# A change to a kernel

A Trainium2 kernel in Tile for eight cores. Each change is traced through the code before it is run; then its result is given, and at the end why.

## The inputs

From the reference program:

~~~python
D_MODEL = 1024
BATCH = 1
SEQ = 256
DEPTH = 2
CTX_LEN = 256
GRID_W = 64
N_MIXERS = 2
N_HEADS = 8
HEAD_DIM = 64
V_DIM = 2 * HEAD_DIM
QK_WIDTH = N_HEADS * 2 * HEAD_DIM
V_WIDTH = N_HEADS * V_DIM
ROPE_THETA = 10000.0
ROPE_PAIRS = HEAD_DIM // 4
N_FOURIER_GROUPS = 4
FOURIER_GROUP = D_MODEL // N_FOURIER_GROUPS
D_FF = 2816
N_MOD = 9
Q_BLOCK = 128
EPS = 1e-6
N_ATTN_LAYERS = (DEPTH + N_MIXERS - 1) // N_MIXERS
N_FOURIER_LAYERS = DEPTH // N_MIXERS
kernel_name = "hybrid_diffattn_fnet_macaron_dit_block"
_drawn_inputs = setup_float32
def setup_float32(seed: int = 0) -> dict:
    key = jax.random.key(0)
    ks = jax.random.split(key, 24)
    nrm = jax.random.normal
    f32 = jnp.float32
    NA, NF = N_ATTN_LAYERS, N_FOURIER_LAYERS
    return {
        "x": nrm(ks[0], (BATCH, SEQ, D_MODEL), f32),
        "c": nrm(ks[1], (BATCH, D_MODEL), f32),
        "ctx": nrm(ks[2], (BATCH, CTX_LEN, D_MODEL), f32),
        "c_ctx": nrm(ks[3], (D_MODEL,), f32),
        "norm_g": 1.0 + 0.05 * nrm(ks[4], (DEPTH, 3, D_MODEL), f32),
        "w_mod": 0.5 * nrm(ks[5], (DEPTH, D_MODEL, N_MOD * D_MODEL), f32) * D_MODEL ** -0.5,
        "b_mod": 0.01 * nrm(ks[6], (DEPTH, N_MOD * D_MODEL), f32),
        "ffn1_w_gu": nrm(ks[7], (DEPTH, D_MODEL, 2 * D_FF), f32) * D_MODEL ** -0.5,
        "ffn1_w_d": nrm(ks[8], (DEPTH, D_FF, D_MODEL), f32) * D_FF ** -0.5,
        "ffn2_w_gu": nrm(ks[9], (DEPTH, D_MODEL, 2 * D_FF), f32) * D_MODEL ** -0.5,
        "ffn2_w_d": nrm(ks[10], (DEPTH, D_FF, D_MODEL), f32) * D_FF ** -0.5,
        "attn_w_qkv": nrm(ks[11], (NA, D_MODEL, 2 * QK_WIDTH + V_WIDTH), f32) * D_MODEL ** -0.5,
        "attn_w_o": nrm(ks[12], (NA, V_WIDTH, D_MODEL), f32) * V_WIDTH ** -0.5,
        "attn_q_g": 1.0 + 0.05 * nrm(ks[13], (NA, HEAD_DIM), f32),
        "attn_k_g": 1.0 + 0.05 * nrm(ks[14], (NA, HEAD_DIM), f32),
        "attn_lam_q1": 0.1 * nrm(ks[15], (NA, HEAD_DIM), f32),
        "attn_lam_k1": 0.1 * nrm(ks[16], (NA, HEAD_DIM), f32),
        "attn_lam_q2": 0.1 * nrm(ks[17], (NA, HEAD_DIM), f32),
        "attn_lam_k2": 0.1 * nrm(ks[18], (NA, HEAD_DIM), f32),
        "attn_sub_g": 1.0 + 0.05 * nrm(ks[19], (NA, V_DIM), f32),
        "fourier_w": nrm(ks[20], (NF, D_MODEL, D_MODEL), f32) * D_MODEL ** -0.5,
    }
def setup_float32(seed=0):
    import zlib
    import numpy as np
    out = dict(_drawn_inputs(seed))
    spreads = {}
    factors = {'norm_g': 2.694,
     'b_mod': 3.318,
     'attn_q_g': 8.0,
     'attn_k_g': 8.0,
     'attn_lam_q1': 6.559,
     'attn_lam_k1': 8.0,
     'attn_lam_q2': 6.974,
     'attn_lam_k2': 8.0,
     'attn_sub_g': 4.837}
    for name, (base, spread) in spreads.items():
        noise = np.random.default_rng([zlib.crc32(name.encode()), seed]).standard_normal(out[name].shape)
        drawn = base * np.exp(spread * noise) if base else spread * noise
        out[name] = __import__('jax').numpy.asarray(drawn.astype(out[name].dtype))
    for name, factor in factors.items():
        out[name] = (out[name] * factor).astype(out[name].dtype)
    return out
def setup_inputs():
    return {k: jnp.asarray(v).astype(jnp.bfloat16) for k, v in setup_float32(0).items()}
~~~

## The kernel

This version passes the check below.

~~~python
import math
import numpy as np
import ml_dtypes
import concourse.bass as bass
from concourse import mybir
A8 = ("core_a", "core_b", "hbm")
ALU = mybir.AluOpType
AF = mybir.ActivationFunctionType
AX = mybir.AxisListType
F32, F16, BF, I32 = mybir.dt.float32, mybir.dt.float16, mybir.dt.bfloat16, mybir.dt.int32
GRP = [list(range(8))]
FF = 352
MT = ((0, 128), (128, 128), (256, 96))
def input_shard_spec():
    return {
        "c": (None, A8),
        "c_ctx": (A8,),
        "w_mod": (None, A8, None),
        "ffn1_w_d": (None, A8, None),
        "ffn2_w_d": (None, A8, None),
        "attn_w_o": (None, A8, None),
        "fourier_w": (None, None, A8),
    }
def _consts():
    n = np.arange(256)
    ang = 2 * np.pi * np.outer(n, n) / 256
    C = (np.cos(ang) / 16).reshape(2, 128, 256).transpose(1, 0, 2).reshape(128, 512)
    S = (np.sin(ang) / 16).reshape(2, 128, 256).transpose(1, 0, 2).reshape(128, 512)
    ident = np.eye(128)
    perm = np.zeros((128, 128))
    for p in range(128):
        perm[p ^ 16, p] = 1.0
    k16 = np.concatenate([ident, perm, C, S, -S], axis=1).astype(np.float16)
    blk = np.kron(np.eye(2), np.ones((64, 64))) / 64
    kbf = np.concatenate([ident, blk, np.full((128, 128), 1 / 1024), np.full((128, 128), 1 / 128)], axis=1)
    kbf = kbf.astype(ml_dtypes.bfloat16)
    rows = np.repeat(np.arange(4, dtype=np.float32), 64)
    cols = np.tile(np.arange(64, dtype=np.float32), 4)
    inv = (10000.0 ** (-(np.arange(16, dtype=np.float32) / 16))).astype(np.float32)
    a = np.concatenate([rows[:, None] * inv, cols[:, None] * inv], axis=-1).reshape(256, 2, 16)
    cos, sin = np.cos(a), np.sin(a)
    ct = np.zeros((128, 256), np.float32)
    st = np.zeros((128, 256), np.float32)
    for p in range(128):
        ax, hh, i = (p // 32) % 2, (p // 16) % 2, p % 16
        ct[p] = cos[:, ax, i]
        st[p] = sin[:, ax, i] * (-1.0 if hh == 0 else 1.0)
    kf = np.concatenate([ct, st], axis=1).astype(np.float32)
    return k16, kbf, kf
def kernel(tc, ins, outs):
    nc = tc.nc
    V, S, P, T, Y = nc.vector, nc.scalar, nc.gpsimd, nc.tensor, nc.sync
    ET = mybir.EngineType
    NOSYNC = mybir.DependencyInfo(mybir.DependencyClass.NoSync, mybir.DependencyReason.DATA)
    SYNC = mybir.DependencyInfo(mybir.DependencyClass.Sync, mybir.DependencyReason.DATA)
    c16, cbf, cf = _consts()
    d16, dbf, dfl = nc.inline_tensor(c16, name="k16"), nc.inline_tensor(cbf, name="kbf"), nc.inline_tensor(cf, name="kfl")
    pid = Y.partition_id()
    with tc.sbuf_pool(name="sb", bufs=1) as sb, tc.sbuf_pool(name="wk", bufs=2) as wk, tc.psum_pool(name="ps", bufs=1) as ps, tc.manual_schedule(engines={ET.PE, ET.Activation, ET.DVE, ET.SP, ET.Pool}):
        def bank(tag, bufs, dt=F32):
            return ps.tile([128, 512] if dt == F32 else [128, 1024], dt, tag=tag, bufs=bufs, name=tag)
        def gu_bank(dt=F32):
            return bank("gu", 3, dt)
        def dn_bank(dt=F32):
            return bank("dn", 3, dt)
        def sm_bank(dt=F32):
            return bank("sm", 2, dt)
        MW = {"m0": 32, "m1": 64, "m2": 24, "m3": 72}
        order = "m0 m1 p0 p1 h0 r0 p0 h1 r1 p1 m2 h0 r0 h1 r1 p0 p1 h0 h1 r0 m3 r1 p0 h0 r0 p1 h1 p0 r1 h0 r0 p1 h1 r1 f h0 h1 r0 r1 p0 o0 p1 o1".split()
        loads = []
        paced = [False]
        def ld(out, in_, after=None):
            i = Y.dma_start(out=out, in_=in_)
            if paced[0]:
                tc.add_manual_dep(i.ins, loads[-2].ins.name, SYNC, reason="pace")
            if after is not None:
                tc.add_manual_dep(i.ins, after.ins.name, SYNC, reason="pace")
            loads.append(i)
            return i
        craw = sb.tile([128, 2], BF, name="craw")
        wm0 = sb.tile([128, 9216], BF, tag="wm", name="wm0")
        k16 = sb.tile([128, 1792], F16, name="k16s")
        kbf = sb.tile([128, 512], BF, name="kbfs")
        kfl = sb.tile([128, 512], F32, name="kfls")
        id16, perm16 = k16[:, 0:128], k16[:, 128:256]
        idbf, blk64, on1024, on128 = kbf[:, 0:128], kbf[:, 128:256], kbf[:, 256:384], kbf[:, 384:512]
        xt = [wk.tile([128, 1024], BF, tag="rv", bufs=4, name=f"xt{g}") for g in range(4)]
        xo = sb.tile([64, 1024], BF, name="xo")
        bm = sb.tile([72, 2, 128], BF, name="bm")
        ng = sb.tile([48, 128], BF, name="ng")
        tok = [ins["ctx"][0][0:128, :], ins["ctx"][0][128:256, :], ins["x"][0][0:128, :], ins["x"][0][128:256, :]]
        wgu, wd = {}, {}
        def ld_gu(l, f, parts=1):
            w = sb.tile([128, 8, 2, FF], BF, name=f"wgu{l}{f}")
            wgu[l, f] = w
            n = 8 // parts
            out = []
            for j in range(2):
                src = ins[f"ffn{f}_w_gu"][l][:, bass.ds(pid * FF + j * 2816, FF)].rearrange("(k p) f -> p k f", p=128)
                for q in range(parts):
                    out.append(lambda o=w[:, q * n:(q + 1) * n, j, :], s=src[:, q * n:(q + 1) * n, :], **kw: ld(o, s, **kw))
            return out
        def ld_d(l, f):
            w = sb.tile([128, 3, 1024], BF, name=f"wd{l}{f}")
            ld(w[:, 0:2, :], ins[f"ffn{f}_w_d"][l][0:256, :].rearrange("(k p) f -> p k f", p=128))
            ld(w[0:96, 2, :], ins[f"ffn{f}_w_d"][l][256:352, :])
            wd[l, f] = w
        S.dma_start(out=craw[:, 0:1], in_=ins["c"][0].rearrange("(p o) -> p o", o=1))
        S.dma_start(out=craw[:, 1:2], in_=ins["c_ctx"].rearrange("(p o) -> p o", o=1))
        ld(xt[0][:], tok[0])
        ld(k16[:, 0:256], d16[:, 0:256])
        ld(wm0[:, 0:2048], ins["w_mod"][0][:, 0:2048])
        ld(kbf[:], dbf[:, :])
        ld(ng[:], ins["norm_g"].rearrange("l j (a p) -> (l j a) p", p=128))
        ld(bm[:], ins["b_mod"].rearrange("l (b p) -> b l p", p=128))
        ld(xt[1][:], tok[1])
        gu01 = ld_gu(0, 1, 2)
        gu01[0]()
        eps = sb.tile([128, 1], F32, name="eps")
        V.memset(eps[:], 1e-6)
        mhalf = sb.tile([128, 1], F32, name="mhalf")
        V.memset(mhalf[:], -0.5)
        ones1 = sb.tile([1, 128], F32, name="ones1")
        V.memset(ones1[:], 1.0)
        wz = sb.tile([128, 128], F16, name="wz")
        V.memset(wz[:], 0.0)
        def warm(n, tile):
            for _ in range(n):
                T.matmul(tile[:, 0:128], lhsT=wz[:], rhs=wz[:], start=True, stop=True)
        def rsqrt(out, v, w, name):
            t = wk.tile([128, w], F32, tag=f"rs_t{w}", name=name + "t")
            u = wk.tile([128, w], F32, tag=f"rs_u{w}", name=name + "u")
            V.tensor_scalar(out.bitcast(I32), v.bitcast(I32), -0.5, float(0x5F1FFFF9), ALU.mult, ALU.add)
            yield
            V.tensor_tensor(t[:], out, out, ALU.mult)
            yield
            V.scalar_tensor_tensor(u[:], t[:], -0.703952253, v, ALU.mult, ALU.mult)
            yield
            V.scalar_tensor_tensor(out, u[:], 0.703952253 * 2.38924456, out, ALU.add, ALU.mult)
            yield
            V.tensor_tensor(t[:], out, out, ALU.mult)
            yield
            V.scalar_tensor_tensor(u[:], t[:], -0.5, v, ALU.mult, ALU.mult)
            yield
            V.scalar_tensor_tensor(out, u[:], 1.5, out, ALU.add, ALU.mult)
        def run(*gens):
            gens = list(gens)
            while gens:
                for g in list(gens):
                    if next(g, StopIteration) is StopIteration:
                        gens.remove(g)
        def late(g, n):
            for _ in range(n):
                yield
            yield from g
        opened = []
        def out_tile(kind):
            c = kind[0]
            if c == "p":
                return wk.tile([128, 8, 128], F16, tag="rv", bufs=4, name="rv")
            if c == "h":
                return wk.tile([128, 8, 8, 16], F16, tag="hall", bufs=4, name="hall")
            if c == "r":
                return wk.tile([128, 8, 16], F32, tag="rb", bufs=4, name="rb")
            if c == "m":
                return sb.tile([128, 8, MW[kind]], F32, name="mr" + kind)
            if c == "f":
                return sb.tile([128, 8, 2, 16], F16, name="fr")
            return wk.tile([128, 1024], BF, tag="xr", name="oall")
        def view(kind, t):
            if kind[0] == "h":
                return t[:].rearrange("p r a t -> p r (a t)")
            if kind[0] == "f":
                return t[:].rearrange("p a h t -> p a (h t)")
            return t[:]
        def open_next():
            if not order or opened:
                return
            kind = order.pop(0)
            t = out_tile(kind)
            o = view(kind, t)
            cm = tc.collective(replica_groups=GRP, shared_outs=[o], sems=1, stream=kind)
            opened.append((kind, t, o, cm, cm.__enter__()))
        def exchange(kind, in_):
            open_next()
            k2, t, o, cm, cc = opened.pop()
            assert k2 == kind, (k2, kind)
            c = kind[0]
            pat = dict(rearrange="R p S f -> S p R f") if c in "pf" else dict(repeat="R p f -> S (R p) f" if c == "o" else "R p f -> S p R f")
            inc = cc.remote_dma_broadcast_einops(o, in_, remote_sem=cc.sems[0], **pat)
            cc.wait_inc(cc.sems[0], inc, acquire=[o])
            cm.__exit__(None, None, None)
            open_next()
            return t
        wms = [wm0]
        cs = sb.tile([128, 2], F16, name="cs")
        S.activation(cs[:], craw[:], AF.Silu)
        cop = {}
        def mods_partial(l, b0, b1, nv, name, stream):
            n = b1 - b0
            pm = sm_bank()
            for b in range(b0, b1):
                T.matmul(pm[:, (b - b0) * nv:(b - b0 + 1) * nv], lhsT=wms[l][:, b * 128:(b + 1) * 128], rhs=cs[:, 0:nv], start=True, stop=True)
            mine = sb.tile([128, n * nv], F32, name=name + "p")
            cop[name] = V.tensor_copy(mine[:], pm[:, 0:n * nv])
            return exchange(stream, mine[:])
        bt = sb.tile([128, 2, 72], F32, name="bt")
        gt = sb.tile([128, 2, 3, 8], F32, name="gt")
        md = {(0, 0): sb.tile([128, 9, 8], F32, name="md00"), (0, 1): sb.tile([128, 9, 8], F32, name="md01"), (1, 0): sb.tile([128, 9, 8], F32, name="md10")}
        md16 = {}
        coef = {}
        def mods_finish(l, every, b0, b1, nv):
            n = b1 - b0
            tot = sb.tile([128, n * nv], F32, name=f"mt{l}{b0}")
            V.tensor_reduce(tot[:], every[:].rearrange("p r f -> p f r"), AX.X, ALU.add)
            for v in reversed(range(nv)):
                V.tensor_tensor(md[l, v][:].rearrange("p k a -> p (k a)")[:, b0:b1], tot[:].rearrange("p (n v) -> p n v", v=nv)[:, :, v], bt[:, l, b0:b1], ALU.add)
        def mod_ab(l, v, j):
            a = sb.tile([128, 8], F32, name=f"ca{l}{v}{j}")
            V.scalar_tensor_tensor(a[:], md[l, v][:, 3 * j + 1, :], 1.0, gt[:, l, j, :], ALU.add, ALU.mult)
            coef[l, v, j] = (a, md[l, v][:, 3 * j, :])
        def mod_b16(l, j, vs):
            t = sb.tile([128, 8, len(vs)], F16, name=f"sh{l}{j}")
            for i, v in enumerate(vs):
                V.tensor_scalar(t[:, :, i], md[l, v][:, 3 * j, :], 16.0 if (l, j) == (1, 1) else 1.0, None, ALU.mult)
            md16[l, j] = t
        def mod_gate(l, v, j):
            if j == 1:
                coef[l, v, "g", j] = md[l, v][:, 5, :]
            else:
                g = sb.tile([128, 8], F32, name=f"cg{l}{v}{j}")
                V.tensor_scalar(g[:], md[l, v][:, 3 * j + 2, :], 8.0, None, ALU.mult)
                coef[l, v, "g", j] = g[:]
        ss = [sb.tile([128, 1], F32, name=f"ss{g}") for g in range(4)]
        r0 = [sb.tile([128, 1], F32, name=f"r0{g}") for g in range(4)]
        xT = {}
        def stat(g, eng):
            junk = wk.tile([128, 1024], F16, tag="junk", name="junk")
            if eng is S:
                S.activation(junk[:], xt[g][:], AF.Square, scale=1 / 32, accum_out=ss[g][:])
            else:
                V.scalar_tensor_tensor(junk[:], xt[g][:], 1 / 1024, xt[g][:], ALU.mult, ALU.mult, accum_out=ss[g][:])
            if g == 0:
                V.tensor_scalar(ss[g][:], ss[g][:], 1e-6, None, ALU.add)
                run(rsqrt(r0[g][:], ss[g][:], 1, "r0n"))
            else:
                P.tensor_scalar(ss[g][:], ss[g][:], 1e-6, None, ALU.add)
                P.tensor_tensor(r0[g][:], ss[g][:], mhalf[:], ALU.pow)
        def xnorm(g, split=False):
            xr = wk.tile([128, 1024], F16, tag="xr", name="xr")
            V.tensor_scalar(xr[:], xt[g][:], r0[g][:], None, ALU.mult)
            pxs = [dn_bank(F16), dn_bank(F16)] if split else [dn_bank(F16)] * 2
            for a in range(8):
                T.transpose(pxs[a // 4][:, a * 128:(a + 1) * 128], xr[:, a * 128:(a + 1) * 128], id16)
            xT[g] = pxs
        h0 = [wk.tile([128, 8, 8, 16], F16, tag="hall", bufs=4, name=f"h0{g}").rearrange("p r a t -> p (r a t)").rearrange("p (a q) -> p a q", a=8) for g in range(4)]
        def h0_evac(g, eng):
            a_, b_ = coef[0, 1 if g < 2 else 0, 0]
            for a in KO:
                src = xT[g][a // 4][:, a * 128:(a + 1) * 128]
                if eng is V or (eng is None and a < 4):
                    V.tensor_scalar(h0[g][:, a, :], src, a_[:, a:a + 1], b_[:, a:a + 1], ALU.mult, ALU.add)
                else:
                    S.activation(h0[g][:, a, :], src, AF.Identity, bias=b_[:, a:a + 1], scale=a_[:, a:a + 1])
        KO = (0, 4, 1, 5, 2, 6, 3, 7)
        wp = gu_bank()
        warm(30, wp)
        stat(0, V)
        m00 = mods_partial(0, 0, 16, 2, "m00", "m0")
        xnorm(0, True)
        pb = sm_bank(BF)
        T.transpose(pb[:, 144:192], ng[:], idbf[0:48, 0:48])
        for l in range(2):
            T.transpose(pb[:, l * 72:(l + 1) * 72], bm[:, l, :], idbf[0:72, 0:72])
        V.tensor_copy(gt[:].rearrange("p l j a -> p (l j a)"), pb[:, 144:192])
        V.tensor_copy(bt[:].rearrange("p l b -> p (l b)"), pb[:, 0:144])
        stat(1, S)
        gu01[1](after=cop["m00"])
        gu01[2]()
        gu01[3]()
        ld(xt[2][:], tok[2])
        ld(wm0[:, 2048:4096], ins["w_mod"][0][:, 2048:4096])
        ld(wm0[:, 4096:6144], ins["w_mod"][0][:, 4096:6144])
        ld(xt[3][:], tok[3])
        ld_d(0, 1)
        for g in range(4):
            ld(xo[g * 16:(g + 1) * 16, :], (ins["ctx"][0] if g < 2 else ins["x"][0])[bass.ds(pid * 16 + (g % 2) * 128, 16), :])
        wq = sb.tile([128, 8, 3, 128], BF, name="wq")
        def loads_2(after):
          for j in (1, 2, 0):
            ld(wq[:, :, j, :], ins["attn_w_qkv"][0][:, bass.ds(pid * 128 + j * 1024, 128)].rearrange("(k p) f -> p k f", p=128), after=after if j == 1 else None)
          for j_, nm in enumerate(("attn_q_g", "attn_k_g")):
            for hf in range(2):
                Y.dma_start(out=qkg[hf * 64:(hf + 1) * 64, j_:j_ + 1], in_=ins[nm][0].rearrange("(p o) -> p o", o=1))
          ld(kfl[:], dfl[:, :])
          ld(wm0[:, 6144:9216], ins["w_mod"][0][:, 6144:9216])
          Y.dma_start(out=sg[:], in_=ins["attn_sub_g"][0].rearrange("(p o) -> p o", o=1))
          for j_, nm in enumerate(("attn_lam_q1", "attn_lam_k1", "attn_lam_q2", "attn_lam_k2")):
            Y.dma_start(out=lamv[:, j_, :], in_=ins[nm][:, :])
          ld(wo[:], ins["attn_w_o"][0])
          paced[0] = True
        qkg = sb.tile([128, 2], BF, name="qkg")
        sg = sb.tile([128, 1], BF, name="sg")
        lamv = sb.tile([1, 4, 64], BF, name="lamv")
        wo = sb.tile([128, 1024], BF, name="wo")
        def late_loads(after):
            gu = ld_gu(0, 2, 2)
            gu[0](after=after)
            for i in gu[1:]:
                i()
            ld_d(0, 2)
            ld(k16[:, 256:1792], d16[:, 256:1792])
            ld(wf[:], ins["fourier_w"][0].rearrange("(g k p) f -> p g k f", g=4, p=128))
            wm1 = sb.tile([128, 9216], BF, tag="wm", name="wm1")
            wms.append(wm1)
            for j in range(6):
                ld(wm1[:, j * 1536:(j + 1) * 1536], ins["w_mod"][1][:, j * 1536:(j + 1) * 1536])
            for i in ld_gu(1, 1, 2):
                i()
            ld_d(1, 1)
            for i in ld_gu(1, 2, 2):
                i()
            ld_d(1, 2)
        wf = sb.tile([128, 4, 2, 128], BF, name="wf")
        warm(20, wp)
        mods_finish(0, m00, 0, 16, 2)
        mod_ab(0, 1, 0)
        h0_evac(0, None)
        xnorm(1)
        mod_ab(0, 0, 0)
        h0_evac(1, V)
        def gu_tile(act, mi, rhs, l, f, rb=None):
            m0, mw = MT[mi]
            pg = gu_bank()
            for j in range(2):
                for i, k in enumerate(KO):
                    T.matmul(pg[0:mw, j * 128:(j + 1) * 128], lhsT=wgu[l, f][:, k, j, m0:m0 + mw], rhs=rhs(k), start=(i == 0), stop=(i == 7))
            sl = wk.tile([128, 128], F32, tag="sl", bufs=3, name="sl")
            if rb is None:
                S.activation(sl[0:mw, :], pg[0:mw, 0:128], AF.Silu)
                V.scalar_tensor_tensor(act[0:mw, mi, :], pg[0:mw, 128:256], 0.0625, sl[0:mw, :], ALU.mult, ALU.mult)
            else:
                r, bg = rb
                gr = wk.tile([128, 2, 128], F32, tag="gr", bufs=3, name="gr")
                V.tensor_tensor(gr[0:mw, 0, :], pg[0:mw, 0:128], r[0:mw], ALU.mult)
                S.activation(sl[0:mw, :], gr[0:mw, 0, :], AF.Silu, bias=bg[0:mw, mi:mi + 1])
                V.scalar_tensor_tensor(gr[0:mw, 1, :], pg[0:mw, 128:256], 0.0625, r[0:mw], ALU.mult, ALU.mult)
                return lambda: V.scalar_tensor_tensor(act[0:mw, mi, :], gr[0:mw, 1, :], bg[0:mw, 3 + mi:4 + mi], sl[0:mw, :], ALU.add, ALU.mult)
        def ffn_gu(rhs, l, f, rb=None, between=()):
            act = wk.tile([128, 3, 128], F16, tag="act", bufs=3, name="act")
            between = list(between)
            pend = None
            for mi in range(3):
                p2 = gu_tile(act, mi, rhs, l, f, rb)
                if pend is not None:
                    pend()
                pend = p2
                if between:
                    b = between.pop(0)
                    if b is not None:
                        b()
            if pend is not None:
                pend()
            return act
        def ffn_bias(l, f, j):
            pm = sm_bank()
            for jj in range(2):
                for mi, (m0, mw) in enumerate(MT):
                    c = jj * 3 + mi
                    for k in range(8):
                        T.matmul(pm[0:mw, c:c + 1], lhsT=wgu[l, f][:, k, jj, m0:m0 + mw], rhs=md16[l, j][:, k, :], start=(k == 0), stop=(k == 7))
            t = sb.tile([128, 6], F32, name=f"gb{l}{f}")
            for c0, c1, mw in ((0, 2, 128), (2, 3, 96), (3, 5, 128), (5, 6, 96)):
                V.tensor_scalar(t[0:mw, c0:c1], pm[0:mw, c0:c1], 1.0 if c0 < 3 else 0.0625, None, ALU.mult)
            return t
        def down(act, w, kts, gate, stream, mid=None):
            part = wk.tile([128, 8, 8, 16], F16, tag="part", bufs=3, name="part")
            pds = [dn_bank(), dn_bank()]
            n = len(kts)
            early = [(h, i) for h in range(2) for i in range(n - 1)]
            for h, i in early + [(0, n - 1), (1, n - 1)]:
                mi, mw = kts[i]
                if i == n - 1 and h == 0 and mid is not None:
                    mid()
                for q in range(4):
                    T.matmul(pds[h][:, q * 128:(q + 1) * 128], lhsT=w(mi, mw, h * 4 + q), rhs=act(mi, mw), start=(i == 0 and q == 0), stop=(i == n - 1 and q == 3))
            for a in range(4):
                S.activation(part[:, :, a, :], pds[0][:, a * 128:(a + 1) * 128].rearrange("p (s t) -> p s t", s=8), AF.Identity, scale=gate[:, a:a + 1])
            V.tensor_tensor(part[:].rearrange("p s a t -> p a s t")[:, 4:8], pds[1][:].rearrange("p (a s t) -> p a s t", a=4, s=8), gate[:, 4:8, None, None].to_broadcast([128, 4, 8, 16]), ALU.mult)
            return exchange("p" + stream, part[:].rearrange("p s a t -> p s (a t)"))
        def ffn_down(act, l, f, gate, stream, mid=None):
            return down(lambda mi, mw: act[0:mw, mi, :], lambda mi, mw, a: wd[l, f][0:mw, mi, a * 128:(a + 1) * 128], [(i, m[1]) for i, m in enumerate(MT)], gate, stream, mid)
        def resid_sum(rv, xr):
            psu = sm_bank()
            for r in range(8):
                T.matmul(psu[:, 0:128], lhsT=id16, rhs=rv[:, r, :], start=(r == 0), stop=(r == 7))
            return V.tensor_tensor(xr[:].rearrange("p a t -> p (a t)"), xr[:].rearrange("p a t -> p (a t)"), psu[:, 0:128], ALU.add)
        def norm_send(xr, a_, stream):
            xa = wk.tile([128, 8, 16], F16, tag="xa", bufs=3, name="xa")
            V.tensor_tensor(xa[:], xr[:], a_[:, :, None].to_broadcast([128, 8, 16]), ALU.mult)
            sq = wk.tile([128, 8, 16], BF, tag="sq", bufs=3, name="sq")
            S.activation(sq[:], xr[:], AF.Square)
            h = exchange("h" + stream, xa[:].rearrange("p a t -> p (a t)"))
            return h, sq
        def norm_rms(sq, stream, out, lnexp):
            pm = sm_bank()
            for a in range(8):
                T.matmul(pm[:, 0:16], lhsT=on1024, rhs=sq[:, a, :], start=(a == 0), stop=(a == 7))
            rr = wk.tile([128, 16], F32, tag="rr", bufs=3, name="rr")
            if lnexp:
                S.activation(rr[:], pm[:, 0:16], AF.Ln, bias=eps[:])
                last["rr"] = S.activation(rr[:], rr[:], AF.Exp, scale=-0.5)
                rb = exchange("r" + stream, rr[:])
                out.append(rb[:].rearrange("p r t -> p (r t)"))
                return
            yield
            vv = wk.tile([128, 16], F32, tag="vv", bufs=3, name="vv")
            V.tensor_scalar(vv[:], pm[:, 0:16], 1e-6, None, ALU.add)
            yield from rsqrt(rr[:], vv[:], 16, "nr")
            rb = exchange("r" + stream, rr[:])
            out.append(rb[:].rearrange("p r t -> p (r t)"))
        st = ("0", "1")
        acts = [None] * 4
        hA, rA, sqs = [None] * 4, [None] * 4, [None] * 4
        def n1(g, j, l=0):
            v = 1 if g < 2 else 0
            resid_sum(rvs[g], xres[g])
            hA[g], sqs[g] = norm_send(xres[g], coef[l, v, j][0], st[g % 2])
        last = {}
        def n2g(g):
            o = []
            yield from norm_rms(sqs[g], st[g % 2], o, False)
            rA[g] = o[0]
        def n2(g, lnexp=False):
            o = []
            run(norm_rms(sqs[g], st[g % 2], o, lnexp))
            rA[g] = o[0]
        rvs = [None] * 4
        xres = []
        def own_rows():
            po = sm_bank(BF)
            for a in range(8):
                T.transpose(po[:, a * 64:(a + 1) * 64], xo[:, a * 128:(a + 1) * 128], idbf[0:64, 0:64])
            for g in range(4):
                t = sb.tile([128, 8, 16], F32, name=f"xres{g}")
                V.tensor_copy(t[:], po[:, 0:512].rearrange("p (a q) -> p a q", a=8)[:, :, g * 16:(g + 1) * 16])
                xres.append(t)
        mm = {}
        def m01_send():
            mm["01"] = mods_partial(0, 16, 48, 2, "m01", "m1")
        stat(2, S)
        acts[0] = ffn_gu(lambda k: h0[0][:, k, :], 0, 1)
        xnorm(2)
        acts[1] = ffn_gu(lambda k: h0[1][:, k, :], 0, 1, between=(lambda: (h0_evac(2, V), m01_send(), loads_2(cop["m01"])), lambda: stat(3, S), None))
        xnorm(3)
        acts[2] = ffn_gu(lambda k: h0[2][:, k, :], 0, 1, between=(lambda: h0_evac(3, S), None, own_rows))
        mods_finish(0, mm["01"], 16, 48, 2)
        for v in (1, 0):
            mod_gate(0, v, 0)
            mod_ab(0, v, 1)
        mod_gate(0, 0, 1)
        mod_b16(0, 1, (0, 1))
        rvs[0] = ffn_down(acts[0], 0, 1, coef[0, 1, "g", 0], st[0])
        acts[3] = ffn_gu(lambda k: h0[3][:, k, :], 0, 1)
        S.preload_act_table_set("natural_log_exp_and_others")
        rvs[1] = ffn_down(acts[1], 0, 1, coef[0, 1, "g", 0], st[1])
        n1(0, 1)
        gf = sb.tile([128, 2, 2], F32, name="gf")
        qkg16 = sb.tile([128, 2], F16, name="qkg16")
        V.tensor_copy(qkg16[:], qkg[:])
        pgx = sm_bank()
        T.matmul(pgx[:, 0:2], lhsT=id16, rhs=qkg16[:], start=True, stop=True)
        T.matmul(pgx[:, 2:4], lhsT=perm16, rhs=qkg16[:], start=True, stop=True)
        V.tensor_copy(gf[:].rearrange("p s j -> p (s j)"), pgx[:, 0:4])
        V.tensor_scalar(gf[:, :, 0], gf[:, :, 0], 0.125, None, ALU.mult)
        ctab = sb.tile([128, 2, 2, 256], F32, name="ctab")
        for s in range(2):
            for j in range(2):
                V.tensor_scalar(ctab[:, s, j, :], kfl[:, s * 256:(s + 1) * 256], gf[:, s, j:j + 1], None, ALU.mult)
        rvs[2] = ffn_down(acts[2], 0, 1, coef[0, 0, "g", 0], st[0], lambda: n2(0, True))
        n1(1, 1)
        rvs[3] = ffn_down(acts[3], 0, 1, coef[0, 0, "g", 0], st[1], lambda: n2(1, True))
        m02 = mods_partial(0, 48, 72, 1, "m02", "m2")
        gb = {}
        qb_ = sb.tile([128, 3, 2], F32, name="qkvb")
        pm = sm_bank()
        for j in range(3):
            for k in range(8):
                T.matmul(pm[:, j * 2:j * 2 + 2], lhsT=wq[:, k, j, :], rhs=md16[0, 1][:, k, :], start=(k == 0), stop=(k == 7))
        V.tensor_copy(qb_[:].rearrange("p j v -> p (j v)"), pm[:, 0:6])
        lp = sb.tile([1, 2, 64], F32, name="lp")
        V.tensor_tensor(lp[:], lamv[:, 0::2, :], lamv[:, 1::2, :], ALU.mult)
        ls = sb.tile([1, 2], F32, name="ls")
        V.tensor_reduce(ls[:], lp[:], AX.X, ALU.add)
        le = sb.tile([1, 2], F32, name="le")
        S.activation(le[:], ls[:], AF.Exp)
        nl = sb.tile([1, 1], F32, name="nl")
        V.scalar_tensor_tensor(nl[:], le[:, 1:2], -0.2, le[:, 0:1], ALU.add, ALU.subtract)
        sgs = sb.tile([128, 1], F32, name="sgs")
        V.tensor_scalar(sgs[:], sg[:], 0.8, None, ALU.mult)
        qk = sb.tile([128, 2, 256], F16, name="qk")
        kc = sb.tile([128, 256], F16, name="kc")
        vtok = sb.tile([128, 4, 128], F16, name="vtok")
        def proj(g):
            pk = dn_bank()
            js = (1, 2) if g < 2 else (0, 1, 2)
            for j in js:
                for k in range(8):
                    T.matmul(pk[:, j * 128:(j + 1) * 128], lhsT=wq[:, k, j, :], rhs=hA[g][:, :, k, :], start=(k == 0), stop=(k == 7))
            return pk
        def qkv(g, pk):
            v = 1 if g < 2 else 0
            n0 = 1 if g < 2 else 0
            nn = 2 - n0
            t0 = (g % 2) * 128
            W = nn * 128
            raw = wk.tile([128, 3, 128], F32, tag="raw", name="raw")
            V.tensor_tensor(raw[:, n0:3, :], pk[:, n0 * 128:384].rearrange("p (j t) -> p j t", t=128), rA[g][:, None, :].to_broadcast([128, 3 - n0, 128]), ALU.mult)
            yield
            r16 = wk.tile([128, 2, 128], F16, tag="r16", name="r16")
            sq = wk.tile([128, 2, 128], BF, tag="hsq", name="hsq")
            for j in range(n0, 2):
                S.activation(sq[:, j, :], raw[:, j, :], AF.Square, bias=qb_[:, j, v:v + 1])
            V.tensor_tensor(r16[:, n0:2, :], raw[:, n0:2, :], qb_[:, n0:2, v:v + 1].to_broadcast([128, nn, 128]), ALU.add)
            if g >= 2:
                psw = gu_bank()
                T.matmul(psw[:, 0:256], lhsT=perm16, rhs=r16[:].rearrange("p j t -> p (j t)"), start=True, stop=True)
            pm = sm_bank()
            T.matmul(pm[:, 0:W], lhsT=blk64, rhs=sq[:, n0:2, :].rearrange("p j t -> p (j t)"), start=True, stop=True)
            yield
            r = wk.tile([128, 2, 128], F32, tag="hr", name="hr")
            rf = r[:, n0:2, :].rearrange("p j t -> p (j t)")
            S.activation(rf, pm[:, 0:W], AF.Ln, bias=eps[:])
            S.activation(rf, rf, AF.Exp, scale=-0.5)
            if g >= 2:
                m1 = wk.tile([128, 2, 128], F32, tag="m1", name="m1")
                m2 = wk.tile([128, 2, 128], F32, tag="m2", name="m2")
                V.tensor_tensor(m1[:], r16[:], ctab[:, 0, :, t0:t0 + 128], ALU.mult)
                V.tensor_tensor(m2[:], psw[:, 0:256].rearrange("p (j t) -> p j t", j=2), ctab[:, 1, :, t0:t0 + 128], ALU.mult)
                V.tensor_tensor(m1[:], m1[:], m2[:], ALU.add)
                V.tensor_tensor(qk[:, :, t0:t0 + 128], m1[:], r[:], ALU.mult)
            else:
                V.scalar_tensor_tensor(kc[:, t0:t0 + 128], r16[:, 1, :], gf[:, 0, 1:2], r[:, 1, :], ALU.mult, ALU.mult)
            yield
            vT = wk.tile([128, 128], F16, tag="vT", name="vT")
            S.activation(vT[:], raw[:, 2, :], AF.Identity, bias=qb_[:, 2, v:v + 1])
            pv = sm_bank(F16)
            T.transpose(pv[:, 0:128], vT[:], id16)
            S.copy(vtok[:, g, :], pv[:, 0:128])
        n1(2, 1)
        pks = [proj(0)]
        n2(2, True)
        n1(3, 1)
        pks.append(proj(1))
        n2(3, True)
        late_loads(last["rr"])
        pks.append(proj(2))
        run(qkv(0, pks[0]), late(qkv(1, pks[1]), 1))
        pks.append(proj(3))
        run(qkv(2, pks[2]), late(qkv(3, pks[3]), 1))
        pnl = sm_bank()
        T.matmul(pnl[:, 0:1], lhsT=ones1[:], rhs=nl[:], start=True, stop=True)
        nlam = sb.tile([128, 1], F32, name="nlam")
        V.tensor_copy(nlam[:], pnl[:, 0:1])
        es, rz = {}, {}
        def scores(qb, c):
            pS = gu_bank()
            q_ = qk[c * 64:(c + 1) * 64, 0, qb * 128:(qb + 1) * 128]
            T.matmul(pS[:, 0:256], lhsT=q_, rhs=kc[c * 64:(c + 1) * 64, :], start=True, stop=True)
            T.matmul(pS[:, 256:512], lhsT=q_, rhs=qk[c * 64:(c + 1) * 64, 1, :], start=True, stop=True)
            nm = wk.tile([128, 1], F32, tag="nm", bufs=4, name="nm")
            V.tensor_reduce(nm[:], pS[:], AX.X, ALU.max, negate=True)
            yield
            e = wk.tile([128, 512], F16, tag="e", bufs=4, name="e")
            z = wk.tile([128, 1], F32, tag="z", bufs=4, name="z")
            S.activation(e[:], pS[:], AF.Exp, bias=nm[:], accum_out=z[:])
            yield
            r = wk.tile([128, 1], F32, tag="rz", bufs=4, name="rz")
            V.reciprocal(r[:], z[:])
            if c == 1:
                V.tensor_tensor(r[:], r[:], nlam[:], ALU.mult)
                V.tensor_scalar(e[:], e[:], r[:], None, ALU.mult)
            es[qb, c], rz[qb, c] = e, r
        on = {}
        def attend(qb):
            am = wk.tile([128, 512], F16, tag="am", name="am")
            V.scalar_tensor_tensor(am[:], es[qb, 0][:], rz[qb, 0][:], es[qb, 1][:], ALU.mult, ALU.add)
            yield
            pT = sm_bank(F16)
            for kb in range(4):
                T.transpose(pT[:, kb * 128:(kb + 1) * 128], am[:, kb * 128:(kb + 1) * 128], id16)
            aT = wk.tile([128, 512], F16, tag="aT", name="aT")
            if qb == 0:
                S.copy(aT[:], pT[:, 0:512])
            else:
                V.tensor_copy(aT[:], pT[:, 0:512])
            yield
            pO = dn_bank()
            for kb in range(4):
                T.matmul(pO[:, 0:128], lhsT=vtok[:, kb, :], rhs=aT[:, kb * 128:(kb + 1) * 128], start=(kb == 0), stop=(kb == 3))
            osq = wk.tile([128, 128], BF, tag="osq", name="osq")
            S.activation(osq[:], pO[:, 0:128], AF.Square)
            yield
            pm = sm_bank()
            T.matmul(pm[:, 0:128], lhsT=on128, rhs=osq[:], start=True, stop=True)
            ro = wk.tile([128, 128], F32, tag="ro", name="ro")
            S.activation(ro[:], pm[:, 0:128], AF.Ln, bias=eps[:])
            S.activation(ro[:], ro[:], AF.Exp, scale=-0.5)
            yield
            t = wk.tile([128, 128], F16, tag="on", name="on")
            V.scalar_tensor_tensor(t[:], pO[:, 0:128], sgs[:], ro[:], ALU.mult, ALU.mult)
            on[qb] = t
            rvs[2 + qb] = down(lambda mi, mw: on[qb][:], lambda mi, mw, a: wo[:, a * 128:(a + 1) * 128], [(0, 128)], coef[0, 0, "g", 1], st[qb])
        def both(a, b, c):
            run(a, b)
            yield
            yield from c
        run(scores(0, 0), late(scores(0, 1), 0), late(scores(1, 0), 1), late(scores(1, 1), 1))
        run(attend(0), attend(1))
        mods_finish(0, m02, 48, 72, 1)
        mod_ab(0, 0, 2)
        mod_gate(0, 0, 2)
        mod_b16(0, 2, (0,))
        gb[0, 2] = ffn_bias(0, 2, 2)
        S.preload_act_table(AF.Silu)
        def ffn_layer(l, f, gate, bias, nxt, pre=(None, None, None), post=(), mid=()):
            h2 = hA[2]
            a0 = ffn_gu(lambda k: h2[:, :, k, :], l, f, (rA[2], bias), between=pre[:3])
            g3 = n2g(3) if pre[0] is None and pre[2] is not None else None
            rvs[2] = ffn_down(a0, l, f, gate, st[0], (lambda: next(g3)) if g3 else None)
            if g3:
                run(g3)
            h3, r3 = hA[3], rA[3]
            if nxt is not None:
                bt_ = (None, lambda: n1(2, nxt[1], nxt[0]), lambda: n2(2))
            else:
                bt_ = (None, None, lambda: final(0))
            a1 = ffn_gu(lambda k: h3[:, :, k, :], l, f, (r3, bias), between=bt_)
            for m in post:
                m()
            rvs[3] = ffn_down(a1, l, f, gate, st[1])
            for m in mid:
                m()
        def final(i):
            resid_sum(rvs[2 + i], xres[2 + i])
            xb = wk.tile([128, 8, 16], BF, tag="xb", name="xb")
            V.tensor_copy(xb[:], xres[2 + i][:])
            pt = sm_bank(BF)
            for a in range(8):
                T.transpose(pt[0:16, a * 128:(a + 1) * 128], xb[:, a, :], idbf)
            ot = wk.tile([16, 1024], BF, tag="junk", name="ot")
            V.tensor_copy(ot[:], pt[0:16, :])
            oall = exchange("o" + st[i], ot[:])
            Y.dma_start(out=outs[0][0][i * 128:(i + 1) * 128, :], in_=oall[:])
        pq = sb.tile([128, 8, 2, 128], F16, name="pq")
        def fold(s):
            for mt in range(2):
                pp = dn_bank()
                for kt in range(2):
                    o = 256 + s * 512 + kt * 256 + mt * 128
                    T.matmul(pp[:].rearrange("p (g f) -> p g f", g=4), lhsT=k16[:, o:o + 128], rhs=wf[:, :, kt, :], start=(kt == 0), stop=(kt == 1))
                if mt == 0:
                    V.tensor_copy(pq[:, mt::2, s, :], pp[:].rearrange("p (g f) -> p g f", g=4))
                else:
                    S.copy(pq[:, mt::2, s, :], pp[:].rearrange("p (g f) -> p g f", g=4))
        fold(0)
        n1(2, 2)
        fold(1)
        n1(3, 2)
        n2(2)
        m1 = mods_partial(1, 0, 72, 1, "m1", "m3")
        def mods1_fin():
            mods_finish(1, m1, 0, 72, 1)
            for j in range(3):
                mod_ab(1, 0, j)
                mod_gate(1, 0, j)
                mod_b16(1, j, (0,))
        def bias(l, f, j):
            def go():
                gb[l, f] = ffn_bias(l, f, j)
            return go
        ffn_layer(0, 2, coef[0, 0, "g", 2], gb[0, 2], (1, 0), pre=(lambda: n2(3), None, mods1_fin), post=(bias(1, 1, 0),))
        ffn_layer(1, 1, coef[1, 0, "g", 0], gb[1, 1], (1, 1), pre=(None, None, lambda: n1(3, 0, 1)))
        pf = dn_bank()
        for i in range(2):
            g = 2 + i
            if i == 1:
                n1(3, 1, 1)
                g3 = n2g(3)
                run(g3)
            hc = wk.tile([128, 8, 128], F16, tag="hc", name="hc")
            hv = hA[g][:].rearrange("p r a t -> p a r t")
            V.tensor_copy(hc[:, 0:4, :].rearrange("p a (r t) -> p a r t", r=8), hv[:, 0:4])
            S.copy(hc[:, 4:8, :].rearrange("p a (r t) -> p a r t", r=8), hv[:, 4:8])
            ph = dn_bank()
            for n_, k in enumerate(KO):
                T.matmul(ph[:, 0:256], lhsT=hc[:, k, :], rhs=pq[:, k, :, :].rearrange("p s f -> p (s f)"), start=(n_ == 0), stop=(n_ == 7))
            prt = sm_bank()
            T.matmul(prt[:, 0:1], lhsT=rA[g][0:1, :], rhs=ones1[0:1, 0:1], start=True, stop=True)
            rt = wk.tile([128, 1], F32, tag="rt", name="rt")
            V.tensor_copy(rt[:], prt[:, 0:1])
            t = wk.tile([128, 256], F16, tag="hp", name="hp")
            V.tensor_scalar(t[:], ph[:, 0:256], rt[:], None, ALU.mult)
            for s in range(2):
                o = 256 + (0 if s == 0 else 1024) + i * 256
                T.matmul(pf[:, 0:256], lhsT=t[:, s * 128:(s + 1) * 128], rhs=k16[:, o:o + 256], start=(i == 0 and s == 0), stop=(i == 1 and s == 1))
            if i == 0:
                for k in range(8):
                    T.matmul(pf[:, 0:1], lhsT=pq[:, k, 0, :], rhs=md16[1, 1][:, k, :], start=False, stop=False)
        fo = sb.tile([128, 8, 2, 16], F16, name="fo")
        V.tensor_copy(fo[:].rearrange("p s h t -> p h s t"), pf[:, 0:256].rearrange("p (h s t) -> p h s t", h=2, s=8))
        fr = exchange("f", fo[:].rearrange("p s h t -> p s (h t)"))
        gb[1, 2] = ffn_bias(1, 2, 2)
        tmp = wk.tile([128, 8, 2, 16], F32, tag="ftmp", name="ftmp")
        V.tensor_tensor(tmp[:], fr[:], coef[1, 0, "g", 1][:, :, None, None].to_broadcast([128, 8, 2, 16]), ALU.mult)
        for i in range(2):
            g = 2 + i
            V.tensor_tensor(xres[g][:], xres[g][:], tmp[:, :, i, :], ALU.add)
            hA[g], sqs[g] = norm_send(xres[g], coef[1, 0, 2][0], st[i])
        n2(2)
        n2(3)
        ffn_layer(1, 2, coef[1, 0, "g", 2], gb[1, 2], None)
        final(1)
~~~

## The check

Each version is built for the chip and then run in the instruction-level simulator with its race detector on. The run must end, and the outputs must be finite and agree with the reference within bounds. A version can fail by a data race, a semaphore race, a deadlock, NaN or inf, wrong values, a read of memory that it has not written, or a refusal by the build. The simulator fills memory that was never written with NaN and refuses most reads of bytes that still belong to an earlier tile. Tile gives a tile its slot at its first write; tiles of one tag take their slots in the order in which the code first writes them, while other ready work may be reordered; a deadlock over slots is found when the kernel is built.

## Change 1, to the kernel above

~~~diff
--- before.py
+++ after.py
@@ -66,7 +66,7 @@
         def sm_bank(dt=F32):
             return bank("sm", 2, dt)
         MW = {"m0": 32, "m1": 64, "m2": 24, "m3": 72}
-        order = "m0 m1 p0 p1 h0 r0 p0 h1 r1 p1 m2 h0 r0 h1 r1 p0 p1 h0 h1 r0 m3 r1 p0 h0 r0 p1 h1 p0 r1 h0 r0 p1 h1 r1 f h0 h1 r0 r1 p0 o0 p1 o1".split()
+        order = "m0 m1 p0 p1 c0 p0 c1 p1 h0 r0 h1 r1 m2 p0 p1 h0 h1 r0 m3 r1 p0 h0 p1 r0 h1 p0 r1 h0 p1 r0 h1 r1 f h0 h1 r0 r1 p0 o0 p1 o1".split()
         loads = []
         paced = [False]
         def ld(out, in_, after=None):
@@ -120,6 +120,8 @@
         V.memset(eps[:], 1e-6)
         mhalf = sb.tile([128, 1], F32, name="mhalf")
         V.memset(mhalf[:], -0.5)
+        ones16 = sb.tile([16, 128], F32, name="ones16")
+        V.memset(ones16[:], 1.0)
         ones1 = sb.tile([1, 128], F32, name="ones1")
         V.memset(ones1[:], 1.0)
         wz = sb.tile([128, 128], F16, name="wz")
@@ -160,6 +162,8 @@
                 return wk.tile([128, 8, 128], F16, tag="rv", bufs=4, name="rv")
             if c == "h":
                 return wk.tile([128, 8, 8, 16], F16, tag="hall", bufs=4, name="hall")
+            if c == "c":
+                return wk.tile([128, 8, 160], F16, tag="hctx", name="hctx")
             if c == "r":
                 return wk.tile([128, 8, 16], F32, tag="rb", bufs=4, name="rb")
             if c == "m":
@@ -342,9 +346,9 @@
             else:
                 r, bg = rb
                 gr = wk.tile([128, 2, 128], F32, tag="gr", bufs=3, name="gr")
-                V.tensor_tensor(gr[0:mw, 0, :], pg[0:mw, 0:128], r[0:mw], ALU.mult)
+                V.tensor_tensor(gr[0:mw, 0, :].rearrange("p (r t) -> p r t", r=8), pg[0:mw, 0:128].rearrange("p (r t) -> p r t", r=8), r[0:mw], ALU.mult)
                 S.activation(sl[0:mw, :], gr[0:mw, 0, :], AF.Silu, bias=bg[0:mw, mi:mi + 1])
-                V.scalar_tensor_tensor(gr[0:mw, 1, :], pg[0:mw, 128:256], 0.0625, r[0:mw], ALU.mult, ALU.mult)
+                V.scalar_tensor_tensor(gr[0:mw, 1, :].rearrange("p (r t) -> p r t", r=8), pg[0:mw, 128:256].rearrange("p (r t) -> p r t", r=8), 0.0625, r[0:mw], ALU.mult, ALU.mult)
                 return lambda: V.scalar_tensor_tensor(act[0:mw, mi, :], gr[0:mw, 1, :], bg[0:mw, 3 + mi:4 + mi], sl[0:mw, :], ALU.add, ALU.mult)
         def ffn_gu(rhs, l, f, rb=None, between=()):
             act = wk.tile([128, 3, 128], F16, tag="act", bufs=3, name="act")
@@ -404,6 +408,22 @@
             return h, sq
         def norm_rms(sq, stream, out, lnexp):
             pm = sm_bank()
+            if not lnexp:
+                for a in range(8):
+                    T.matmul(pm[0:16, 0:1], lhsT=sq[:, a, :], rhs=on1024[:, 0:1], start=(a == 0), stop=(a == 7))
+                yield
+                v1 = wk.tile([16, 1], F32, tag="v1", name="v1")
+                V.tensor_scalar(v1[:], pm[0:16, 0:1], 1e-6, None, ALU.add)
+                P.tensor_tensor(v1[:], v1[:], mhalf[0:16, :], ALU.pow)
+                yield
+                dg = wk.tile([16, 16], F32, tag="dg", name="dg")
+                V.tensor_scalar(dg[:], id16[0:16, 0:16], v1[:], None, ALU.mult)
+                T.matmul(pm[:, 16:32], lhsT=ones16[:], rhs=dg[:], start=True, stop=True)
+                rr = wk.tile([128, 16], F32, tag="rr", bufs=3, name="rr")
+                V.tensor_copy(rr[:], pm[:, 16:32])
+                rb = exchange("r" + stream, rr[:])
+                out.append(rb)
+                return
             for a in range(8):
                 T.matmul(pm[:, 0:16], lhsT=on1024, rhs=sq[:, a, :], start=(a == 0), stop=(a == 7))
             rr = wk.tile([128, 16], F32, tag="rr", bufs=3, name="rr")
@@ -411,26 +431,37 @@
                 S.activation(rr[:], pm[:, 0:16], AF.Ln, bias=eps[:])
                 last["rr"] = S.activation(rr[:], rr[:], AF.Exp, scale=-0.5)
                 rb = exchange("r" + stream, rr[:])
-                out.append(rb[:].rearrange("p r t -> p (r t)"))
-                return
-            yield
-            vv = wk.tile([128, 16], F32, tag="vv", bufs=3, name="vv")
-            V.tensor_scalar(vv[:], pm[:, 0:16], 1e-6, None, ALU.add)
-            yield from rsqrt(rr[:], vv[:], 16, "nr")
-            rb = exchange("r" + stream, rr[:])
-            out.append(rb[:].rearrange("p r t -> p (r t)"))
+                out.append(rb)
         st = ("0", "1")
         acts = [None] * 4
         hA, rA, sqs = [None] * 4, [None] * 4, [None] * 4
         def n1(g, j, l=0):
             v = 1 if g < 2 else 0
             resid_sum(rvs[g], xres[g])
+            if v == 1:
+                a_ = coef[l, v, j][0]
+                xc = wk.tile([128, 160], F16, tag="xc", name="xc")
+                V.tensor_tensor(xc[:, 0:128].rearrange("p (a t) -> p a t", a=8), xres[g][:], a_[:, :, None].to_broadcast([128, 8, 16]), ALU.mult)
+                sq = wk.tile([128, 8, 16], BF, tag="sq", bufs=3, name="sq")
+                S.activation(sq[:], xres[g][:], AF.Square)
+                hA[g], sqs[g] = xc, sq
+                return
             hA[g], sqs[g] = norm_send(xres[g], coef[l, v, j][0], st[g % 2])
         last = {}
         def n2g(g):
             o = []
             yield from norm_rms(sqs[g], st[g % 2], o, False)
             rA[g] = o[0]
+        def n2c(g):
+            pm = sm_bank()
+            for a in range(8):
+                T.matmul(pm[:, 0:16], lhsT=on1024, rhs=sqs[g][:, a, :], start=(a == 0), stop=(a == 7))
+            rr = hA[g][:, 128:160].bitcast(F32)
+            S.activation(rr, pm[:, 0:16], AF.Ln, bias=eps[:])
+            S.activation(rr, rr, AF.Exp, scale=-0.5)
+            t = exchange("c" + st[g % 2], hA[g][:])
+            hA[g] = t[:, :, 0:128].rearrange("p r (a t) -> p r a t", a=8)
+            rA[g] = t[:, :, 128:160].bitcast(F32)
         def n2(g, lnexp=False):
             o = []
             run(norm_rms(sqs[g], st[g % 2], o, lnexp))
@@ -477,10 +508,9 @@
         for s in range(2):
             for j in range(2):
                 V.tensor_scalar(ctab[:, s, j, :], kfl[:, s * 256:(s + 1) * 256], gf[:, s, j:j + 1], None, ALU.mult)
-        rvs[2] = ffn_down(acts[2], 0, 1, coef[0, 0, "g", 0], st[0], lambda: n2(0, True))
+        rvs[2] = ffn_down(acts[2], 0, 1, coef[0, 0, "g", 0], st[0], lambda: n2c(0))
         n1(1, 1)
-        rvs[3] = ffn_down(acts[3], 0, 1, coef[0, 0, "g", 0], st[1], lambda: n2(1, True))
-        m02 = mods_partial(0, 48, 72, 1, "m02", "m2")
+        rvs[3] = ffn_down(acts[3], 0, 1, coef[0, 0, "g", 0], st[1], lambda: n2c(1))
         gb = {}
         qb_ = sb.tile([128, 3, 2], F32, name="qkvb")
         pm = sm_bank()
@@ -515,7 +545,7 @@
             t0 = (g % 2) * 128
             W = nn * 128
             raw = wk.tile([128, 3, 128], F32, tag="raw", name="raw")
-            V.tensor_tensor(raw[:, n0:3, :], pk[:, n0 * 128:384].rearrange("p (j t) -> p j t", t=128), rA[g][:, None, :].to_broadcast([128, 3 - n0, 128]), ALU.mult)
+            V.tensor_tensor(raw[:, n0:3, :].rearrange("p j (r t) -> p j r t", r=8), pk[:, n0 * 128:384].rearrange("p (j r t) -> p j r t", r=8, t=16), rA[g][:, None, :, :].to_broadcast([128, 3 - n0, 8, 16]), ALU.mult)
             yield
             r16 = wk.tile([128, 2, 128], F16, tag="r16", name="r16")
             sq = wk.tile([128, 2, 128], BF, tag="hsq", name="hsq")
@@ -553,6 +583,7 @@
         n1(3, 1)
         pks.append(proj(1))
         n2(3, True)
+        m02 = mods_partial(0, 48, 72, 1, "m02", "m2")
         late_loads(last["rr"])
         pks.append(proj(2))
         run(qkv(0, pks[0]), late(qkv(1, pks[1]), 1))
@@ -623,23 +654,25 @@
         mod_b16(0, 2, (0,))
         gb[0, 2] = ffn_bias(0, 2, 2)
         S.preload_act_table(AF.Silu)
-        def ffn_layer(l, f, gate, bias, nxt, pre=(None, None, None), post=(), mid=()):
+        def ffn_layer(l, f, gate, bias, nxt, pre=(None, None, None), g3=None, btw=None, post=()):
             h2 = hA[2]
-            a0 = ffn_gu(lambda k: h2[:, :, k, :], l, f, (rA[2], bias), between=pre[:3])
-            g3 = n2g(3) if pre[0] is None and pre[2] is not None else None
+            a0 = ffn_gu(lambda k: h2[:, :, k, :], l, f, (rA[2], bias), between=pre)
+            if g3 is not None:
+                g3 = n2g(3)
             rvs[2] = ffn_down(a0, l, f, gate, st[0], (lambda: next(g3)) if g3 else None)
             if g3:
                 run(g3)
             h3, r3 = hA[3], rA[3]
             if nxt is not None:
-                bt_ = (None, lambda: n1(2, nxt[1], nxt[0]), lambda: n2(2))
+                bt_ = (btw, lambda: n1(2, nxt[1], nxt[0]), None)
             else:
                 bt_ = (None, None, lambda: final(0))
             a1 = ffn_gu(lambda k: h3[:, :, k, :], l, f, (r3, bias), between=bt_)
+            g2 = n2g(2) if nxt is not None else None
+            rvs[3] = ffn_down(a1, l, f, gate, st[1], (lambda: (next(g2), next(g2))) if g2 else None)
+            if g2:
+                run(g2)
             for m in post:
-                m()
-            rvs[3] = ffn_down(a1, l, f, gate, st[1])
-            for m in mid:
                 m()
         def final(i):
             resid_sum(rvs[2 + i], xres[2 + i])
@@ -679,8 +712,8 @@
             def go():
                 gb[l, f] = ffn_bias(l, f, j)
             return go
-        ffn_layer(0, 2, coef[0, 0, "g", 2], gb[0, 2], (1, 0), pre=(lambda: n2(3), None, mods1_fin), post=(bias(1, 1, 0),))
-        ffn_layer(1, 1, coef[1, 0, "g", 0], gb[1, 1], (1, 1), pre=(None, None, lambda: n1(3, 0, 1)))
+        ffn_layer(0, 2, coef[0, 0, "g", 2], gb[0, 2], (1, 0), pre=(lambda: n2(3), None, None), btw=mods1_fin, post=(bias(1, 1, 0),))
+        ffn_layer(1, 1, coef[1, 0, "g", 0], gb[1, 1], (1, 1), pre=(None, None, lambda: n1(3, 0, 1)), g3=True)
         pf = dn_bank()
         for i in range(2):
             g = 2 + i
@@ -696,7 +729,7 @@
             for n_, k in enumerate(KO):
                 T.matmul(ph[:, 0:256], lhsT=hc[:, k, :], rhs=pq[:, k, :, :].rearrange("p s f -> p (s f)"), start=(n_ == 0), stop=(n_ == 7))
             prt = sm_bank()
-            T.matmul(prt[:, 0:1], lhsT=rA[g][0:1, :], rhs=ones1[0:1, 0:1], start=True, stop=True)
+            T.matmul(prt[:, 0:1], lhsT=rA[g][0:1].rearrange("p r t -> p (r t)"), rhs=ones1[0:1, 0:1], start=True, stop=True)
             rt = wk.tile([128, 1], F32, tag="rt", name="rt")
             V.tensor_copy(rt[:], prt[:, 0:1])
             t = wk.tile([128, 256], F16, tag="hp", name="hp")
~~~

### Trace

1. The hunks in order.
- `order` is rewritten with kinds `c0`, `c1`.
- `ones16` [16,128] F32 is added.
- Tag `hctx` [128,8,160] F16 is added, with 2 slots.
- `gu_tile` views `r` as [mw,8,16].
- `norm_rms` gets a new non-`lnexp` branch: one `sm` bank, `v1`, `dg`, and a Pool pow. Both branches append the tile `rb`.
- `n1` for context groups writes `xc` [128,160] without an exchange. `n2c` fills columns 128:160 and exchanges.
- `m02` moves after `n2(3, True)`.
- The `raw` product becomes 4-D.
- `ffn_layer` moves `n2` for group 2 into `down`, and the bias after it.
- The `prt` matmul takes a rearranged `lhsT`.

2. Does every `exchange` meet its entry, given `assert k2 == kind`?
- The calls run m0, m1, then p0 and p1 from `acts[0]` and `acts[1]`.
- `n1(0,1)` sends nothing. `down(acts[2])` calls `mid` before its own exchange, so c0 p0 follows, then c1 p1.
- Next come h0 r0 h1 r1 and m2, then attention p0 p1, then h0 h1 r0 m3.
- Layer (0,2): r1 from `pre[0]`, p0, h0 from `n1(2,0,1)`, p1, and r0 from `run(g2)`.
- Layer (1,1): h1 from `pre[2]`, p0, r1, h0, p1, r0.
- Fourier: h1 r1 f, then h0 h1 r0 r1. The last layer gives p0 o0 p1 o1.
- This equals the new string entry for entry.

3. `open_next` claims an output slot early. Could a slot still have readers written later?
- `hall` (4 slots): `h00` to `h03` fill it. Groups 2 and 3 of attention reuse slots 0 and 1, whose readers `acts[0]` and `acts[1]` are earlier.
- Layer (0,2) reuses slots 2 and 3 after `acts[2]` and `acts[3]`. Layer (1,1) reuses slots 0 and 1 after `proj(2)` and `proj(3)`. The Fourier pair follows a0 and a1 of layer (0,2).
- `rv` (4): the p0 opened after c0 takes the slot of `xt[2]`, already read by `xnorm(2)`. The p1 opened after c1 takes that of `xt[3]`. The attention pair follows `n1(0)` and `n1(1)`.
- `rb` (4): the fifth tile, r0 for layer (1,1), follows both uses in `qkv(2)`.
- `hctx` has two tiles for two slots. No release is owed by a later line.

4. Does the packed payload have all its bytes? `xc[:, 0:128]` is written in `n1`, and `hA[g][:, 128:160].bitcast(F32)` by the Ln and then the Exp: 32 F16 columns, 16 floats, byte offset 256, so 4-byte aligned. The row is 320 bytes, so in `t` the float view steps 80 per rank. `exchange` uses `R p f -> S p R f`, which matches [128,8,160].

5. Can the payload raise NaN? The low half of each float, read as F16, has an all-ones exponent in about 1 of 32 patterns. With 256 context tokens some such patterns are nearly certain. The transfer has F16 at both ends, so it is a plain copy with no cast. Every later arithmetic reader uses `t[:, :, 128:160].bitcast(F32)` or columns 0:128. No computed value becomes NaN. Whether a checker inspects a copy's payload as F16 is not in the printed lines; this stays open as a risk.

6. The new `norm_rms` branch. `lhsT=sq[:, a, :]` is [128,16] and `rhs=on1024[:, 0:1]` is [128,1], both bf16, giving [16,1] token means over eight accumulating matmuls. VectorE reads PSUM into `v1`; GpSimd then uses only SBUF (`v1`, `mhalf[0:16, :]`), which the Trainium skill's PSUM page requires. `dg` is diagonal, and `ones16.T @ dg` gives `rr[p,t] = v1[t]`. The second group's `start=True` clears the bank's bits, but the first group is finished and read: `dg` needs `v1`, which needs that read. No PE/DVE bank conflict follows.

7. Generator counts. `g2` gets two `next` calls: after the matmuls and after the pow. `run(g2)` does the rest after p1. `sqs[2]` is set by `n1(2, ...)` in a1's second gap, before `down`. `g3=True` becomes `n2g(3)` after `pre[2]` has set `sqs[3]`. Its `sm` bank stays held, but `down` uses only `dn`, so the two `sm` slots do not block.

8. Names. `btw=mods1_fin` sets `coef[1,0,0]` before `n1(2,0,1)` reads it. `post` sets `gb[1,1]` before the call that takes it as argument. `h3, r3` are taken after `run(g3)` or `pre[0]`. `last["rr"]` comes from `n2(3, True)`, directly before the moved `m02`.

9. Moved `m02`. It reads `wms[0]` columns 6144:9216, loaded by `loads_2`. `wm1` shares the one `wm` slot and is written in `late_loads`, one line after the matmuls in program order, so its wait points backward. `mods_finish(0, m02, ...)` is still later. The `sm` bank is evacuated by `cop["m02"]`.

10. Shapes. `raw[:, n0:3, :]` becomes [128,3-n0,8,16], as does the PSUM slice. The broadcast for context has free steps 0, 80, 1: three free dimensions. `a_[:, :, None]` on a tile already occurs in `norm_send`, so `rA[g][:, None, :, :]` has a precedent in form. `rA[g][0:1]` flattens contiguously to [1,128].

11. Space, in bytes per partition, padded to 32. The `sb` pool before: `wm` 18432, `wgu` 45056, `wd` 24576, `mr` tiles 6144, `wq` 6144, `ctab` 4096, `pq` 4096, constants 6656, and the rest 18880: 134080. The `wk` pool before: 72128, led by `rv` 8192, `hall` 8192 and `part` 6144. Growth: `hctx` 5120, `xc` 640, `ones16` 512, `v1` 64, `dg` 128, less `vv` 192 and the width-16 rsqrt pair 256, that is 6016. The total is 212224 against 212992 for 208 KiB. It fits with 768 bytes left, on the SBUF page's approximate usable figure.

12. Weighing. Order, slots, banks, names and shapes close. The riskiest access is the float payload inside an F16 tile, closed for values by `rA[g] = t[:, :, 128:160].bitcast(F32)`; a finiteness check on raw copies and the narrow space margin are what remains. The forecast is a pass, with NaN on the way as the likeliest failure.

Verdict before the run: it passes the check (chance of passing: 60 in 100).

### Result

The version produced NaN or inf.

~~~text
concourse.bass_interp.WorkerFailure: Worker process crashed during simulation: 7 (exit code 1)
Worker 7 raised bass_rust.NonfiniteError: xc_793 has 128 nan elements, 0.625%
~~~

## Trying a fix

Step 5 left this open. The message's 128 NaN elements, 0.625% of `xc`'s 128 x 160, are one F16 half per partition: one token's low half. The repair must send the bytes under a dtype that is finite for both parts.

~~~diff
--- before.py
+++ after.py
@@ -164,5 +164,5 @@
                 return wk.tile([128, 8, 8, 16], F16, tag="hall", bufs=4, name="hall")
             if c == "c":
-                return wk.tile([128, 8, 160], F16, tag="hctx", name="hctx")
+                return wk.tile([128, 8, 80], F32, tag="hctx", name="hctx")
             if c == "r":
                 return wk.tile([128, 8, 16], F32, tag="rb", bufs=4, name="rb")
@@ -441,6 +441,6 @@
             if v == 1:
                 a_ = coef[l, v, j][0]
-                xc = wk.tile([128, 160], F16, tag="xc", name="xc")
-                V.tensor_tensor(xc[:, 0:128].rearrange("p (a t) -> p a t", a=8), xres[g][:], a_[:, :, None].to_broadcast([128, 8, 16]), ALU.mult)
+                xc = wk.tile([128, 80], F32, tag="xc", name="xc")
+                V.tensor_tensor(xc[:].bitcast(F16)[:, 0:128].rearrange("p (a t) -> p a t", a=8), xres[g][:], a_[:, :, None].to_broadcast([128, 8, 16]), ALU.mult)
                 sq = wk.tile([128, 8, 16], BF, tag="sq", bufs=3, name="sq")
                 S.activation(sq[:], xres[g][:], AF.Square)
@@ -457,10 +457,10 @@
             for a in range(8):
                 T.matmul(pm[:, 0:16], lhsT=on1024, rhs=sqs[g][:, a, :], start=(a == 0), stop=(a == 7))
-            rr = hA[g][:, 128:160].bitcast(F32)
+            rr = hA[g][:, 64:80]
             S.activation(rr, pm[:, 0:16], AF.Ln, bias=eps[:])
             S.activation(rr, rr, AF.Exp, scale=-0.5)
             t = exchange("c" + st[g % 2], hA[g][:])
-            hA[g] = t[:, :, 0:128].rearrange("p r (a t) -> p r a t", a=8)
-            rA[g] = t[:, :, 128:160].bitcast(F32)
+            hA[g] = t[:].bitcast(F16)[:, :, 0:128].rearrange("p r (a t) -> p r a t", a=8)
+            rA[g] = t[:, :, 64:80]
         def n2(g, lnexp=False):
             o = []
~~~

A finite F16 never has all five exponent bits set, so a pair of them read as F32 never has all eight set; the 16 norms are true floats. The 80-float payload is therefore finite under its own dtype. Bytes, slots and send counts stay the same. The new risk is the whole-tile bitcast from F32 to F16, which widens the last dimension before slicing. Code after the first context exchange is also unproven, but its order and banks traced cleanly. Chance of passing: 80 in 100.

The patched version passed the check.

The run confirms that the patched version stays finite and that nothing hidden behind the first fault fails the check; it was not run on a chip. The patch changes the declared dtype of `xc` and `hctx` and the views on them. The bytes, the 320-byte rows and the sends are as before, so it quiets the check without changing what is computed. It gives up no part of the change and adds no wait.

## Why change 1 failed

The low half of an F32 value is arbitrary mantissa bits, so as F16 it may be NaN or inf. The likely reader is `exchange("c" + st[g % 2], hA[g][:])`. That such a read is judged in its own dtype is not printed; the passing run bears it out. Before the change `rr` travelled as its own F32 tile and `xa` as F16.

Only the checker objects. On a chip the broadcast copies bytes between F16 ends without a cast, and arithmetic reads the proper views.

The trace in hindsight. Step 5 found the fault and then let it go: "Whether a checker inspects a copy's payload as F16 is not in the printed lines; this stays open as a risk." It had already called such patterns "nearly certain" over 256 context tokens, where 1 in 32 gives about 8. It showed only that the values computed downstream are harmless and left the transfer unjudged, although the check fails a version by NaN or inf.

The lines that showed it were `xc = wk.tile([128, 160], F16, tag="xc", name="xc")` and the send of the whole tile, `hA[g][:]`.

Step 12 weighed this wrongly: it listed the finiteness check as remaining and named NaN as the likeliest failure, and still forecast a pass. The space sum of step 11 adds up to 212224, and the patched version keeps both tile sizes. Step 3 speaks of "both uses in `qkv(2)`", but `qkv` reads `rA[g]` only once, in the `raw` product; its conclusion about the slot stands.

To carry over. When a change packs F32 values into an F16 tile by bitcast, check every read or transfer that covers their bytes in the F16 dtype: the float's low half is an arbitrary F16 pattern. An F32 tile holding finite F16 pairs does not have this problem.
